# A change to a kernel

A Trainium2 kernel in raw Bass. Each change is traced through the code before it is run; then its result is given, and at the end why.

## The inputs

From the reference program:

~~~python
D_MODEL = 1024
BATCH = 1
SEQ = 128
DEPTH = 2
DEC_BATCH = 1
DEC_SEQ = 1024
PAST_LEN = 128
GRID_W = 64
HEAD_DIM = 64
H_ATTN = 6
KV_ATTN = 2
H_MLSTM = 4
H_NBHD = 6
D_FF = 4 * D_MODEL
Q_BLOCK = 128
MLSTM_CHUNK = 64
NA_ROWS = 8
NA_COLS = 16
ROPE_THETA = 10000.0
EPS = 1e-6
N_MOD = 6
W_ATTN = H_ATTN * HEAD_DIM
W_KV = KV_ATTN * HEAD_DIM
W_MLSTM = H_MLSTM * HEAD_DIM
W_NBHD = H_NBHD * HEAD_DIM
MIX_WIDTH = W_ATTN + W_MLSTM + W_NBHD
N_GATES = 4 * H_MLSTM
IN_SPLITS = (W_ATTN, W_KV, W_KV, W_MLSTM, W_MLSTM, W_MLSTM, W_MLSTM, N_GATES, W_NBHD, W_NBHD, W_NBHD)
IN_WIDTH = sum(IN_SPLITS)
kernel_name = "hybrid_diffusion_gqa_mlstm_natten_step"
~~~

The reference program's inputs, by name, type and shape:

~~~text
x_prompt: float32 [1, 128, 1024]
x_sample: float32 [1, 1024, 1024]
c: float32 [1, 1024]
cache_k_attn: float32 [1, 2, 128, 2, 64]
cache_v_attn: float32 [1, 2, 128, 2, 64]
cache_k_nbhd: float32 [1, 2, 128, 6, 64]
cache_v_nbhd: float32 [1, 2, 128, 6, 64]
state_mlstm_C: float32 [1, 2, 2, 4, 64, 64]
state_mlstm_n: float32 [1, 2, 2, 4, 64]
state_mlstm_m: float32 [1, 2, 2, 4]
c_ctx: float32 [1024]
w_ada: float32 [2, 1024, 6144]
b_ada: float32 [2, 6144]
g_pre_mix: float32 [2, 1024]
g_post_mix: float32 [2, 1024]
g_pre_ffn: float32 [2, 1024]
g_post_ffn: float32 [2, 1024]
w_in: float32 [2, 1024, 2832]
q_norm_attn: float32 [2, 64]
k_norm_attn: float32 [2, 64]
mlstm_gate_bias: float32 [2, 16]
mlstm_out_norm: float32 [2, 4, 64]
nbhd_rel_bias: float32 [2, 6, 15, 31]
w_out: float32 [2, 1024, 1024]
w_ffn_up: float32 [2, 1024, 4096]
w_ffn_down: float32 [2, 4096, 1024]
~~~

## The kernel

This version passes the check below. Parts that the changes do not touch are left out, as marked.

~~~python
from contextlib import ExitStack
import concourse.bass as bass
import concourse.mybir as mybir
import numpy as np
ALU = mybir.AluOpType
ACT = mybir.ActivationFunctionType
AX = mybir.AxisListType
F32 = mybir.dt.float32
F32R = mybir.dt.float32r
P = 128
D = 1024
KD = D // P
# ... lines 13 to 20 left out
HD = 64
# ... lines 22 to 62 left out
def shape_constants():
    f = np.float32
    ident = np.eye(P, dtype=f)
# ... lines 66 to 78 left out
    causal = np.zeros((P, 2, P), f)
    causal[:, 0] = np.where(s[:, None] <= s[None, :], 0, NEG)
    causal[:, 1] = np.where(s[:, None] >= s[None, :], 0, NEG)
    row_select = np.zeros((P, 2, 3, P), f)
    for part in range(2):
        for d in range(2):
            for a in range(3):
                row_select[6 * part + 3 * d + a, d, a] = -1
# ... lines 87 to 101 left out
    return {
        "ident": ident, "cos": cos.copy(), "sin": sin.copy(), "causal": causal,
        "outside": np.where(neighbourhood_tables()[1], 0, NEG).astype(f), "row_select": row_select,
# ... lines 105 to 108 left out
        self.eng, self.sem, self.n = eng, sem, 0
# ... lines 110 to 113 left out
def build(nc, I, O):
    sems = {}
    with ExitStack() as ctx:
        sem_stack = ExitStack()
        dve_step = act_step = pool_step = None
        def sem(name):
            if name not in sems:
                sems[name] = sem_stack.enter_context(nc.semaphore(name))
            return sems[name]
# ... lines 123 to 161 left out
        ident = sb("ident_sb", [P, P])
        causal = sb("causal_sb", [P, 2, P], ctx, F32R)
        row_select = sb("row_select_sb", [P, 2, 3, P], ctx, F32R)
        ident_r = sb("ident_rounded", [P, P], ctx, F32R)
# ... lines 166 to 202 left out
        causal_given = gate_flat[:, 2304:2304 + 2 * P].rearrange("p (d t) -> p d t", d=2)
        select_given = gate_flat[:, 2304 + 2 * P:2304 + 8 * P].rearrange("p (d a n) -> p d a n", d=2, a=3)
# ... lines 205 to 242 left out
        A_PIECES = [(OFF_A + 384,), (OFF_A + 512,)] + [(OFF_A + g * HD, OFF_A + (3 + g) * HD) for g in range(3)]
        B_PIECES = [(OFF_B + o,) for o in (256, 384, 512, 640, 0, 128)]
# ... lines 245 to 255 left out
        for l in range(DEPTH):
# ... lines 257 to 296 left out
            class Modulation:
                QUARTER = D // 4
# ... lines 299 to 317 left out
                def sem(self, name):
                    return sem(f"{self.tag}_{name}")
                def clear_rows(self, pool):
# ... lines 321 to 323 left out
                    pool.sem_inc(self.sem("rows_cleared"), 1)
                def load_rows(self, sp):
# ... lines 326 to 331 left out
                    for v in self.gates:
                        of, n = self.vectors[v]
                        for j in range(4):
                            part = I["g_post"][of:of + 1, n // 3, j * self.QUARTER:(j + 1) * self.QUARTER]
                            sp.dma_start(self.gpost[32 * j:32 * j + 2, n // 3, :], part.to_broadcast([2, self.QUARTER])).then_inc(self.sem("g_post_loaded"), 16)
# ... lines 337 to 356 left out
                def turn_row(self, pe, v):
# ... lines 358 to 360 left out
                    for m in range(2):
                        mm = pe.transpose(self.turned_at[:, m * P:(m + 1) * P], self.row[:, v % 2, m * P:(m + 1) * P], ident[:, :])
                    mm.then_inc(self.sem("turned"), 1)
                def take_row(self, act, v):
# ... lines 365 to 367 left out
                    elif v - 2 in self.gates:
# ... lines 369 to 437 left out
            def attention(tag, units, queries, n_turned, at, n_keys, counts):
# ... lines 439 to 474 left out
                def tensor(pe):
                    def turn_queries(p, i):
                        pe.wait_ge(out_done, p)
                        for m in range(3):
                            mm = pe.transpose(q_turned(p)[:, m, :], mix[:, i - 1, m * P:(m + 1) * P], ident[:, :])
                        mm.then_inc(sem("a_q_turned"), 1)
                    def scores(i):
                        if i == 0:
                            pe.wait_ge(sem("p_evicted"), counts["jobs"] - 1)
                            pe.wait_ge(sem("p_lowered"), counts["split"] - 1)
                            pe.wait_ge(sem("p_turned_copied"), counts["turns"])
                        elif i == 1:
                            pe.wait_ge(sem("p_evicted"), counts["jobs"])
# ... lines 488 to 499 left out
                    def turn(i):
                        pe.wait_ge(exp_done, i + 1)
                        for gi, e, n, a, b in units[i]["groups"]:
                            for k in range(a, b):
                                mm = pe.transpose(PTp(i, k, k + 1), P_sb[:, i % 2, k * P:(k + 1) * P], ident[:, :])
                            mm.then_inc(turned, 1)
                    def apply(p):
# ... lines 507 to 518 left out
                        pe.transpose(rden_p(p), spread[:, p % 2, :, :].rearrange("p j d -> p (j d)"), ident[:, :]).then_inc(rden_turned, 1)
                    scores(0)
                    scores(1)
                    for p in range(nu // 2):
# ... lines 523 to 529 left out
                        elif turned_after(p - 1):
# ... lines 531 to 606 left out
            def strip_attention(tag, units, own):
# ... lines 608 to 629 left out
                def tensor(pe):
# ... lines 631 to 642 left out
                    def turn(i):
# ... lines 644 to 646 left out
                        for k in range(units[i]["n"] // P):
                            mm = pe.transpose(PTp(i)[:, k * P:(k + 1) * P], P_sb[:, i % 4, k * P:(k + 1) * P], ident[:, :])
                        mm.then_inc(turned, 1)
                    def apply(p):
# ... lines 651 to 661 left out
                        pe.transpose(rden_p(p), spread[:, p % 2, :, :].rearrange("p j d -> p (j d)"), ident[:, :]).then_inc(rden_turned, 1)
# ... lines 663 to 719 left out
                        dve_step(dve.reciprocal(rden[:, s:s + 2], den[:, s:s + 2]))
                        if p >= 2:
                            dve.wait_ge(rden_turned, p - 1)
                        dve.tensor_copy(spread[:, p % 2, :, :], rden[:, s:s + 2].unsqueeze(2).to_broadcast([P, 2, HD])).then_inc(rden_spread, 1)
                    def output(p):
                        u = units[2 * p]
                        dve.wait_ge(rden_copied, p + 1)
                        a, b = out_p(p), rden_T[:, p % 2, :]
                        if u["table"] is not None:
                            a, b = (x.rearrange("p (r c) -> p r c", c=STRIP) for x in (a, b))
                        dve.tensor_tensor(u["out"], a, b, ALU.mult).then_inc(out_done, 1)
                    for i in range(4):
                        maximum(i)
                    for p in range(nu // 2):
                        copy(dve, 2 * p + 1)
                        spread_rden(p)
                        for i in (2 * p + 4, 2 * p + 5):
                            if i < nu:
                                maximum(i)
                        if p >= 1:
                            output(p - 1)
                    output(nu // 2 - 1)
                return tensor, scalar, vector
            def project_and_attend():
                pieces = PIECES
                NA, NB = len(A_PIECES), len(B_PIECES)
                jobs = [("piece", p, n) for p in range(NA) for n in range(3)] + [("gates", t, 0) for t in range(NT)]
# ... lines 747 to 752 stand in the diff
                AT_PROMPT_SCORES, AT_PROMPT_TURN, AT_PROMPT_APPLY = 59, 61, 63
                AT_QUERIES = (57, len(jobs) - 3, len(jobs) - 3, len(jobs) - 2, len(jobs) - 1)
                GATES_DONE = 3 * NA + NT
                staged = [q for q, (kind, p, n) in enumerate(jobs) if kind == "piece" and p < NA + NB]
                turned_jobs = [q for q, (kind, p, n) in enumerate(jobs) if kind == "piece" and p < NA + 4]
                C_FIRST = first_job[NA + NB]
                scaled = [NA + NB + c for c in range(9) if c % 3 == 2]
                split_jobs = [q for q, (kind, p, n) in enumerate(jobs) if kind == "piece" and p >= NA + NB and (p - NA - NB) % 3]
                turns, place_of = [], {}
                for q, (kind, p, n) in enumerate(jobs):
                    c = p - NA - NB
                    if q in turned_jobs:
                        turns.append((q + 1, "job", q))
                    elif kind == "piece" and c >= 0 and n == 2 and c % 3 == 0:
                        turns += [(q + 1, "rows", (c // 3, e)) for e in range(3)]
                    elif kind == "piece" and c >= 0 and n == 2 and c % 3 == 1:
                        turns.append((q + 1, "prompt", c // 3))
                for i, (_, what, x) in enumerate(turns):
                    place_of[what, x] = i
                AT_TURN, AT_ENDS, AT_LIMITS, AT_COLUMNS = 32, 34, 36, 41
                AT_LOG, AT_EXP, AT_SIGMOID = 30, 38, C_FIRST
                AT_CTX = (3, 6, 9)
                AT_KEYS = (46, 49, 52, 55)
                KEY_TILES = ((0, 1, 2), (3, 4, 5), (6, 7, 8), (CTX_SLOT,))
                TILES = [PROMPT] + list(range(LAT))
                with ExitStack() as own:
                    og_hi = sb("p_og_hi", [P, KD, 272], own, F32R)
# ... lines 780 to 804 left out
                    def piece(at, *shape):
# ... lines 806 to 809 left out
                    raw_, at = piece(0, NT, 16)
                    raw = raw_.rearrange("p (t g) -> p t g", t=NT)
                    e1_, at = piece(at, NT, 8)
                    e1 = e1_.rearrange("p (t h) -> p t h", t=NT)
                    gates_in, at = piece(at, 2, 2, 64)
                    IG, at = piece(at, P)
                    B_, at = piece(at, P)
                    A_, at = piece(at, P)
                    M_, at = piece(at, P)
                    WI, at = piece(at, P)
                    AE, at = piece(at, P)
                    EM, at = piece(at, P)
                    carry_limit, at = piece(at, P)
                    in_order_, at = piece(at, 4, P)
                    in_order = in_order_.rearrange("p (q s) -> p q s", q=4)
                    MT, at = piece(at, P)
                    ends, at = piece(at, 2)
                    ends_placed, at = piece(at, 2, NT)
                    spread_limit, at = piece(at, NT)
                    row_small, at = piece(at, 8)
                    limit, neg_last, dec = row_small[:, 0:1], row_small[:, 1:2], row_small[:, 2:3]
                    dec_placed, at = piece(at, 4, NT)
                    chunk_small, at = piece(at, 64)
# ... lines 833 to 853 left out
                    counts = {"jobs": len(jobs), "split": len(split_jobs), "turns": len(turns)}
# ... lines 855 to 881 left out
                    def first_loads(sp):
                        sp.dma_start(ident[:, :], I["ident"]).then_inc(sem("first_constants_loaded"), 16)
# ... lines 884 to 893 left out
                        for t, k in ((causal_given, "causal"), (select_given, "row_select"), (chunk_tables[:, :], "chunk_tables")):
                            sp.dma_start(t, I[k]).then_inc(sem("constants_loaded"), 16)
                        sp.wait_ge(sem("in_turned"), NT)
                    def first_tensor(pe):
                        pe.wait_ge(sem("first_constants_loaded"), 32)
                        pe.wait_ge(sem("cond_ready"), 1)
                        for t in range(NT):
                            pe.wait_ge(sem("in_normed"), t + 1)
                            if t >= 2:
                                pe.wait_ge(sem("in_copied_dve"), t - 1)
                                pe.wait_ge(sem("in_copied_act"), t - 1)
                            for k in range(KD):
                                mm = pe.transpose(x_turned(t, k // 4)[:, k % 4, :], x[:, t, k * P:(k + 1) * P], ident[:, :])
                            mm.then_inc(sem("in_turned"), 1)
                            if t >= 6:
                                mods.multiply_piece(pe, t - 6)
                        for v in range(2):
                            for k in range(KD):
                                if v * KD + k >= 3:
                                    mods.multiply_piece(pe, v * KD + k)
                                if v == 1 and k == 3:
                                    mods.turn_row(pe, 0)
                            mods.add_bias(pe, v)
                        mods.turn_row(pe, 1)
                    def first_scalar(act):
                        act.dma_start(condT[:, :, :], I["condT"]).then_inc(sem("cond_loaded"), 16)
                        act.wait_ge(sem("cond_loaded"), 16)
                        act.activation(cond_e[:, :, :], condT[:, :, 0:2], ACT.Exp, scale=-1.0).then_inc(sem("cond_exp"), 1)
                        act.wait_ge(sem("small_cleared"), 1)
                        for t in range(NT + 2):
                            if t < NT:
                                act.wait_ge(sem(f"in_x_loaded{t}"), 16)
                                act_step(act.activation(junk, x[:, t, :], ACT.Square, accum_out=ssq[:, t:t + 1]))
                                act.sem_inc(sem("in_squared"), 1)
                            if t >= 2:
                                act.wait_ge(sem("in_turned"), t - 1)
# ... lines 930 to 942 stand in the diff
                                    i = act.activation(src[:, a:z], src[:, a:z], ACT.Identity, bias=shift, scale=scale)
                            i.then_inc(sem("in_high"), 1)
                    def first_pool(pool):
                        pool_step(pool.memset(small[:, :], 0.0))
                        pool.sem_inc(sem("small_cleared"), 1)
                        pool_step(pool.memset(minus_half[:, :], -0.5))
                        pool_step(pool.memset(ones[:, :], 1.0))
                        mods.clear_rows(pool)
                        for t in range(NT):
                            pool.wait_ge(sem("in_squared"), t + 1)
                            pool_step(pool.tensor_scalar(rstd[:, t:t + 1], ssq[:, t:t + 1], 1.0 / D, EPS, ALU.mult, ALU.add))
                            pool.tensor_tensor(rstd[:, t:t + 1], rstd[:, t:t + 1], minus_half[:, 0:1], ALU.pow).then_inc(sem("in_rstd"), 1)
                    def first_vector(dve):
                        dve.wait_ge(sem("cond_exp"), 1)
                        dve_step(dve.tensor_scalar(cond_e[:, :, :], cond_e[:, :, :], 1.0, None, ALU.add))
                        dve_step(dve.reciprocal(cond_e[:, :, :], cond_e[:, :, :]))
                        dve.tensor_tensor(condT[:, :, 0:2], condT[:, :, 0:2], cond_e[:, :, :], ALU.mult).then_inc(sem("cond_ready"), 1)
                        for t in range(NT + 2):
                            if t < NT:
                                dve.wait_ge(sem("in_rstd"), t + 1)
                                dve.tensor_scalar(x[:, t, :], x[:, t, :], rstd[:, t:t + 1], None, ALU.mult).then_inc(sem("in_normed"), 1)
                            if t >= 2:
                                dve.wait_ge(sem("in_turned"), t - 1)
                                dve.tensor_copy(given_tile(t - 2, 0), x_turned(t - 2, 0)).then_inc(sem("in_copied_dve"), 1)
                        mods.take_turned_whole(dve, 0)
                        mods.take_turned_whole(dve, 1)
                        for n in range(3):
# ... lines 970 to 976 stand in the diff
                                dve.tensor_tensor(lo(n)[:, k, :], src, hi[:, k, n * CW:(n + 1) * CW].bitcast(F32), ALU.subtract).then_inc(sem("in_low"), 1)
                        dve.wait_ge(sem("constants_loaded"), 3 * 16)
                        dve_step(dve.tensor_copy(ident_r[:, :], ident[:, :]))
                        dve_step(dve.tensor_copy(causal[:, :, :], causal_given))
                        dve_step(dve.tensor_copy(row_select[:, :, :, :], select_given))
                        dve.sem_inc(sem("constants_rounded"), 1)
                    def bank(q, n):
                        return ps[:, q % 4, 0:n]
                    def turned_to(i):
                        return ps[:, 4 + i % 2, 0:CW]
                    def stage_of(q):
                        return stage[:, staged.index(q) % 4, :]
                    def keeps_columns(p):
                        return NA <= p < NA + 2 or NA + 4 <= p < NA + NB
                    def stage_stores_before(x):
                        return sum(1 for y in range(x % 4, x, 4) if keeps_columns(jobs[staged[y]][1]))
                    def in_strips(to, tokens, n):
                        latents = to[:, 0:LAT * P].rearrange("p (s r c) -> p r s c", r=ROWS, c=STRIP)[:, 6 * n:min(6 * n + 6, ROWS)]
                        n_lat = 384 if n < 2 else 256
                        parts = [(latents, tokens[:, 0:n_lat].rearrange("p (r s c) -> p r s c", s=LAT, c=STRIP))]
                        return parts + ([(to[:, LAT * P:TOK], tokens[:, 256:384])] if n == 2 else [])
                    with nc.Block() as block:
                        @block.sync
                        def _(sp):
                            def store_job(q):
                                p, n = jobs[q][1:]
                                cc, x = slice(n * CW, (n + 1) * CW), staged.index(q)
                                if keeps_columns(p):
                                    sp.wait_ge(sem("p_evicted"), q + 1)
                                    to = b_kT_dram[p - NA] if p < NA + 2 else b_qT_dram[p - NA - 4]
                                    sp.dma_start(to[:, cc], stage_of(q)).then_inc(sem(f"p_stage_stored{x % 4}"), 16)
                                if p < NA + 4:
                                    i = turned_jobs.index(q)
                                    sp.wait_ge(sem("p_turned_copied"), i + 1)
                                    to = (b_k_dram if p < NA + 2 else b_v_dram)[:, 3 * n:3 * n + 3, (p - NA) % 2 * P:(p - NA) % 2 * P + P]
                                    sp.dma_start(to, stage_t[:, i % 3, :].rearrange("t (a c) -> t a c", a=3)).then_inc(sem(f"p_turned_stored{i % 3}"), 16)
                            def store_piece(p):
                                if NA <= p < NA + NB:
                                    for n in range(3):
                                        store_job(first_job[p] + n)
                                elif p >= NA + NB:
                                    c = p - NA - NB
# ... lines 1019 to 1047 left out
                            for p in range(len(pieces)):
# ... lines 1049 to 1060 left out
                                if p == NA + NB + 6:
                                    sp.wait_ge(sem("b_output_gate"), NT)
                                    sp.dma_start(og_dram.rearrange("p (t n) -> p t n", t=NT), OG[:, :, 0:256]).then_inc(sem("p_og_stored"), 16)
                                if p == NA + NB + 2:
# ... lines 1065 to 1068 left out
                                    for d in range(2):
                                        sp.dma_start(O["new_m"][l, d], m_out[32 * d:32 * d + 4, PROMPT:NT]).then_inc(sem("p_rest_stored"), 16)
                                        for part, rows in enumerate((MT_high, MT_low)):
                                            sp.dma_start(stabiliser_dram[part, d].rearrange("t h s -> (t h) s"), rows[64 * d:64 * d + 36, :].bitcast(F32)).then_inc(sem("p_rest_stored"), 16)
# ... lines 1073 to 1076 left out
                            for s in range(4):
                                sp.wait_ge(sem(f"p_stage_stored{s}"), 16 * sum(1 for x, q in enumerate(staged) if x % 4 == s and keeps_columns(jobs[q][1])))
                            for s in range(3):
                                sp.wait_ge(sem(f"p_turned_stored{s}"), 16 * sum(1 for i in range(3 * NA, len(turned_jobs)) if i % 3 == s))
# ... lines 1081 to 1093 left out
                        def _(pe):
# ... lines 1095 to 1122 left out
                            def turn(i, what, x):
# ... lines 1124 to 1128 left out
                                elif what == "rows":
                                    pair, e = x
                                    c = 3 * pair
                                    pe.wait_ge(sem("p_evicted"), last_job[NA + NB + c] + 1)
# ... lines 1133 to 1136 left out
                                for m, block_ in enumerate(blocks):
                                    mm = pe.transpose(turned_to(i)[:, m * P:(m + 1) * P], block_, ident[:, :])
                                mm.then_inc(sem("p_turned"), 1)
                            def turn_context(pair):
# ... lines 1141 to 1144 left out
                                pe.transpose(ps[:, 6, 0:P], ctx_k[:, pair, :], ident[:, :]).then_inc(sem("c_ctx_turned"), 1)
                            def turn_keys(e):
                                if e >= 2:
                                    pe.wait_ge(sem("a_keys_low"), e - 1)
                                elif e == 0:
# ... lines 1150 to 1152 left out
                                for m, t in enumerate(KEY_TILES[e]):
                                    a = a_ctx_k if t == CTX_SLOT else mix[:, t, 384:512]
                                    mm = pe.transpose(ps[:, 6 + e % 2, m * P:(m + 1) * P], a, ident[:, :])
                                mm.then_inc(sem("a_keys_turned"), 1)
                            def turn_gates():
                                pe.wait_ge(sem("b_gates_ready"), 1)
                                for i in range(2):
                                    mm = pe.transpose(ps[:, 6, i * P:(i + 1) * P], gates_in[:, i * P:(i + 1) * P], ident[:, :])
# ... lines 1161 to 1167 left out
                            def turn_columns():
                                pe.wait_ge(sem("b_rows_ready"), 1)
                                for q in range(4):
                                    pe.transpose(ps[:, 6, q * P:(q + 1) * P], in_order[:, q, :], ident[:, :])
# ... lines 1172 to 1176 left out
                            def turn_queries(i):
# ... lines 1178 to 1181 left out
                                elif i <= 2:
                                    pe.wait_ge(sem("prompt_out_done"), 1)
                                for m in range(3):
                                    mm = pe.transpose(ps[:, 6 + i % 2, m * P:(m + 1) * P], mix[:, TILES[i], m * P:(m + 1) * P], ident[:, :])
# ... lines 1186 to 1195 left out
                            def prompt_turn():
                                pe.wait_ge(sem("prompt_exp_done"), 1)
                                for u in range(6):
                                    mm = pe.transpose(prompt_S(u), prompt_P[:, u, :], ident[:, :])
                                mm.then_inc(sem("prompt_probs_turned"), 1)
                            def prompt_apply():
# ... lines 1202 to 1206 left out
                                for g_ in range(3):
                                    mm = pe.transpose(prompt_bank(1)[:, g_, :], prompt_spread[:, g_, :, :].rearrange("p j d -> p (j d)"), ident[:, :])
# ... lines 1209 to 1211 left out
                            for q, (kind, p, n) in enumerate(jobs):
# ... lines 1213 to 1225 left out
                                elif q == AT_ENDS:
                                    gather_ends()
                                elif q == AT_LIMITS:
                                    spread_limits()
                                elif q == AT_COLUMNS:
# ... lines 1231 to 1233 left out
                                elif q == AT_PROMPT_TURN:
                                    prompt_turn()
                                elif q == AT_PROMPT_APPLY:
# ... lines 1237 to 1242 left out
                        def _(act):
                            def piece_high(p):
                                if p >= 3:
                                    act.wait_ge(sem(f"p_loaded{p % 3}"), 16 * projection_loads(p))
                                elif l == 0:
# ... lines 1248 to 1253 left out
                            def evict(q, kind, p, n):
# ... lines 1255 to 1257 left out
                                elif p < NA + NB:
# ... lines 1259 to 1263 left out
                                    act.mul(stage_of(q), bank(q, CW), SCALE if NA <= p < NA + 2 else 1.0).then_inc(sem("p_evicted"), 1)
                                else:
                                    c = p - NA - NB
# ... lines 1267 to 1269 left out
                                    elif n == 0 and c == 0:
                                        for x in range(4):
                                            act.wait_ge(sem(f"p_stage_stored{x}"), 16 * sum(1 for y, j in enumerate(staged) if y % 4 == x and keeps_columns(jobs[j][1])))
                                        for x in range(3):
                                            act.wait_ge(sem(f"p_turned_stored{x}"), 16 * sum(1 for i in range(3 * NA, len(turned_jobs)) if i % 3 == x))
                                    elif n == 0:
# ... lines 1276 to 1284 left out
                            def take_turned(i, what, x):
# ... lines 1286 to 1297 left out
                                _, p, n = jobs[x]
                                tiles = slice(3 * n, 3 * n + 3)
                                if p == 0:
                                    to = mix[:, tiles, 384:512]
                                elif p == 1:
                                    if l == 0 and n == 0:
                                        act.wait_ge(sem("constants_rounded"), 1)
                                    to = a_V[:, tiles, :]
                                elif p < NA:
                                    to = mix[:, tiles, (p - 2) * P:(p - 1) * P]
                                else:
                                    before = sum(1 for y in range(3 * NA, i) if y % 3 == i % 3)
                                    if before:
                                        act.wait_ge(sem(f"p_turned_stored{i % 3}"), 16 * before)
                                    to = stage_t[:, i % 3, :].rearrange("t (a c) -> t a c", a=3)
                                act.copy(to, rows).then_inc(sem("p_turned_copied"), 1)
                            def keys_high(e):
                                act.wait_ge(sem("a_keys_turned"), e + 1)
                                n = len(KEY_TILES[e]) * P
                                at = KEY_TILES[e][0] * P
                                high_parts(act, ps[:, 6 + e % 2, 0:n], k=a_KH[:, :, at:at + n]).then_inc(sem("a_keys_high"), 1)
                            def queries_high(i):
                                act.wait_ge(sem("a_q_turned"), i + 1)
                                high_parts(act, ps[:, 6 + i % 2, 0:384].rearrange("p (m n) -> p m n", m=3), q=queries(i)).then_inc(sem("a_q_high"), 1)
                            def gates_high():
                                act.wait_ge(sem("og_loaded"), 16)
                                act.copy(og_hi[:, :, :], og_raw).then_inc(sem("og_hi"), 1)
                            if l == 0:
                                first_scalar(act)
# ... lines 1327 to 1344 stand in the diff
                                    if at == q:
                                        take_turned(i, what, x)
                                if q in AT_CTX:
                                    pair = AT_CTX.index(q)
                                    act.wait_ge(sem("c_ctx_turned"), pair + 1)
                                    act.copy(ctx_hi[:, pair, :], ps[:, 6, 0:P]).then_inc(sem("c_ctx_high"), 1)
                                if q in AT_KEYS:
                                    keys_high(AT_KEYS.index(q))
                                for i, at in enumerate(AT_QUERIES):
                                    if at == q:
                                        if i:
                                            act.wait_ge(sem("p_projected"), LO0_FREE)
                                        queries_high(i)
                                if q == AT_PROMPT_SCORES:
                                    act.wait_ge(sem("prompt_max_ready"), 1)
                                    act.wait_ge(sem("b_columns_copied"), 1)
                                    for u in range(6):
                                        a = act.activation(prompt_P[:, u, :], prompt_S(u), ACT.Exp, bias=prompt_nmax[:, u:u + 1],
                                                           accum_out=prompt_den[:, u:u + 1])
                                    a.then_inc(sem("prompt_exp_done"), 1)
                                elif q == AT_PROMPT_TURN:
                                    act.wait_ge(sem("prompt_probs_turned"), 1)
                                    act.copy(prompt_PT[:, 0:3, :], prompt_bank(0)).then_inc(sem("prompt_probsT_copied_act"), 1)
                                elif q == AT_PROMPT_APPLY:
                                    act.wait_ge(sem("prompt_applied"), 1)
                                    act.copy(prompt_rden_T, prompt_bank(1)).then_inc(sem("prompt_rden_copied"), 1)
                                if q == AT_LOG:
                                    act.wait_ge(sem("b_gate_abs"), 1)
                                    act_step(act.activation(e1, e1, ACT.Exp, scale=-1.0))
                                    act.activation(e1, e1, ACT.Ln, bias=1.0).then_inc(sem("b_gate_ln"), 1)
                                elif q == AT_EXP:
                                    act.wait_ge(sem("b_arguments"), 1)
                                    act.activation(WI, M_, ACT.Exp, scale=-1.0, bias=limit)
                                    act.activation(AE, A_, ACT.Exp, bias=neg_last)
                                    act.activation(EM, EM, ACT.Exp)
                                    act.activation(dec, dec, ACT.Exp).then_inc(sem("b_exponentials"), 1)
                                elif AT_SIGMOID <= q < AT_SIGMOID + NT:
                                    t = q - AT_SIGMOID
                                    act.activation(OG[:, t, 0:256], OG[:, t, 0:256], ACT.Exp, scale=-1.0).then_inc(sem("b_sigmoid_exp"), 1)
                            attend_scalar(act)
                        @block.gpsimd
                        def _(pool):
                            def piece_low(p):
                                pool.wait_ge(sem("piece_hi"), p + 1)
                                if p >= 2:
                                    pool.wait_ge(sem("p_projected"), last_job[p - 2] + 1)
                                pool.tensor_tensor(w_lo[:, p % 2, :], w_raw[:, p % 3, :], w_hi[:, p % 2, :].bitcast(F32), ALU.subtract).then_inc(sem("piece_lo"), 1)
                            def scale_query(p):
                                pool.wait_ge(sem(f"p_loaded{p % 3}"), 16 * projection_loads(p))
                                slot = w_raw[:, p % 3, :]
                                pool_step(pool.tensor_scalar(slot, slot, SCALE, None, ALU.mult))
                                pool.sem_inc(sem("p_w_scaled"), 1)
                            if l == 0:
                                first_pool(pool)
                            piece_low(0)
                            piece_low(1)
                            pool.wait_ge(sem("og_hi"), 1)
                            pool_step(pool.tensor_tensor(og_lo[:, :, :], og_raw, og_hi[:, :, :].bitcast(F32), ALU.subtract))
                            pool.sem_inc(sem("og_lo"), 1)
                            pool_step(pool.memset(gates_in, 0.0))
                            pool_step(pool.memset(chunk_small, 0.0))
                            pool_step(pool.memset(carry_limit, 1e38))
                            pool.sem_inc(sem("b_gates_cleared"), 1)
                            for p in range(2, NA + 2):
                                piece_low(p)
                            pool.wait_ge(sem("a_rotary_loaded"), 32)
                            for t in range(NT + 2):
                                if 2 <= t < LAT + 2:
                                    u = t - 2
                                    if u >= 2:
                                        pool.wait_ge(sem("a_rotated"), u - 1)
                                    pool.wait_ge(sem("a_normed"), u + 1)
                                    pool.tensor_tensor(r1[:, u % 2, :].rearrange("p (h d) -> p h d", d=HD), mix[:, u, 0:512].rearrange("p (h d) -> p h d", d=HD),
                                                       cos[:, u:u + 1, :].to_broadcast([P, 8, HD]), ALU.mult).then_inc(sem("a_cosines_applied"), 1)
                                if t < NT:
                                    pool.wait_ge(sem("p_turned_copied"), 3 * NA - 2 + t // 3)
                                    if t >= 2:
                                        pool.wait_ge(sem("a_squares_summed"), t - 1)
                                    pool.tensor_tensor(sq[:, t % 2, :], mix[:, t, 0:512], mix[:, t, 0:512], ALU.mult).then_inc(sem("a_squared"), 1)
                                if 1 <= t <= NT:
                                    u = t - 1
                                    pool.wait_ge(sem("a_squares_summed"), t)
                                    pool_step(pool.tensor_scalar(rs[:, u, :], ss[:, u, :], 1.0 / HD, EPS, ALU.mult, ALU.add))
                                    pool.tensor_tensor(rs[:, u, :], rs[:, u, :], minus_half[:, 0:8], ALU.pow).then_inc(sem("a_rstd"), 1)
                                if t == NT - 2:
                                    piece_low(NA + 2)
                            for p in range(NA + 3, len(pieces)):
                                if p + 1 in scaled:
                                    scale_query(p + 1)
                                piece_low(p)
                                if p == NA + NB + 4:
                                    pool.wait_ge(sem("piece_lo"), p + 1)
                                    pool.wait_ge(sem("a_rotated"), NT)
                                    clear_low(pool, a_KL)
                                    pool.sem_inc(sem("a_low_cleared"), 1)
# ... lines 1440 to 1443 left out
                            pool.sem_inc(sem("prompt_out_copied"), 1)
# ... lines 1445 to 1449 left out
                        def _(dve):
# ... lines 1451 to 1455 left out
                            def norm_and_rotate(t):
# ... lines 1457 to 1462 left out
                                if t == PROMPT:
                                    dve.sem_inc(sem("a_rotated"), 1)
                                    return
                                q16 = HD // 4
                                for part in range(2):
                                    src = Z.rearrange("p (h f s d) -> p h f s d", f=2, s=2, d=q16)[:, :, :, 1 - part, :]
                                    dst = r2.rearrange("p (h f s d) -> p h f s d", f=2, s=2, d=q16)[:, :, :, part, :]
                                    tab = sin[:, t:t + 1, :].rearrange("p a (f s d) -> p a f s d", f=2, s=2)[:, :, :, part, :]
# ... lines 1471 to 1473 left out
                                dve.sem_inc(sem("a_rotated"), 1)
# ... lines 1475 to 1490 left out
                            dve.sem_inc(sem("b_gate_abs"), 1)
# ... lines 1492 to 1500 left out
                            dve.sem_inc(sem("b_gates_ready"), 1)
# ... lines 1502 to 1512 left out
                            dve.sem_inc(sem("b_ends_ready"), 1)
# ... lines 1514 to 1520 left out
                            dve.sem_inc(sem("b_limits_ready"), 1)
# ... lines 1522 to 1529 left out
                            dve.sem_inc(sem("b_arguments"), 1)
# ... lines 1531 to 1536 left out
                            dve.sem_inc(sem("b_stabiliser_done"), 1)
# ... lines 1538 to 1542 left out
                            dve.sem_inc(sem("b_rows_ready"), 1)
# ... lines 1544 to 1553 left out
                            dve.sem_inc(sem("b_columns_copied"), 1)
                            def lower(q):
                                _, p, n = jobs[q]
                                c = p - NA - NB
# ... lines 1558 to 1565 left out
                            def output_gate(t):
# ... lines 1567 to 1571 left out
                                dve.sem_inc(sem("b_output_gate"), 1)
                            for q in range(C_FIRST, len(jobs)):
# ... lines 1574 to 1587 left out
                                elif q == AT_PROMPT_TURN:
# ... lines 1589 to 1593 left out
                                elif q == AT_PROMPT_APPLY:
# ... lines 1595 to 1601 left out
            def mixer_c():
                with ExitStack() as own:
# ... lines 1604 to 1626 left out
                    with nc.Block() as block:
# ... lines 1628 to 1631 left out
                        def _(pool):
                            clear_low(pool, c_sets[1][2])
                            pool.sem_inc(sem("c_low_cleared"), 1)
# ... lines 1635 to 1641 left out
                            pool.sem_inc(sem("m_rows_cleared"), 1)
                            pool.wait_ge(out_done, 18)
                            pool_step(pool.memset(b_state, 0.0))
                            pool.sem_inc(sem("b_state_cleared"), 1)
# ... lines 1646 to 1672 left out
            def mixer_b():
                with ExitStack() as own:
# ... lines 1675 to 1704 left out
                    with nc.Block() as block:
                        @block.tensor
                        def _(pe):
                            def scores(i):
# ... lines 1709 to 1717 left out
                                pe.matmul(ps[:, 2, :].rearrange("p (h t) -> p h t", h=4), ident_r[:, :], causal[:, d:d + 1, :].to_broadcast([P, 4, P]), start=True, stop=False)
                                pe.matmul(ps[:, 2, :], row_select[:, d, t // 3, :], m_rows[:, t % 3, :], start=False, stop=True).then_inc(sem("b_masked"), 1)
# ... lines 1720 to 1767 left out
                        def _(act):
                            def square_sums(i):
# ... lines 1770 to 1774 left out
                                for h in range(4):
                                    part = slice(h * HD, (h + 1) * HD)
                                    a = act.activation(squares[:, n % 2, part], mix_b[:, t, part], ACT.Square, accum_out=ss[:, t, h:h + 1])
                                a.then_inc(sem("b_out_summed"), 1)
                            for i, (d, t, c) in enumerate(work):
# ... lines 1780 to 1795 left out
                                elif q == 0 and v - 1 in mods.columns:
# ... lines 1797 to 1904 left out
            def tail():
# ... lines 1906 to 1941 left out
                with ExitStack() as own:
# ... lines 1943 to 1962 left out
                    with nc.Block() as block:
                        @block.sync
                        def _(sp):
# ... lines 1966 to 1976 left out
                            def load_piece(i):
# ... lines 1978 to 1985 left out
                                elif up_at(i) is not None:
# ... lines 1987 to 2017 left out
                        def _(pe):
                            def turn_b(t):
                                if t >= 2:
                                    pe.wait_ge(sem("mix_lo"), t - 1)
                                for k in range(2):
                                    mm = pe.transpose(turned_b(t)[:, k, :], mix_b[:, t, k * P:(k + 1) * P], ident[:, :])
                                mm.then_inc(sem("mix_b_turned"), 1)
                            def turn(u, r):
# ... lines 2026 to 2028 left out
                                elif u == 0:
                                    pe.wait_ge(sem("mix_lo"), NT)
                                elif u < 3 and r == 0:
                                    pe.wait_ge(sem("modulated0"), u)
                                elif u < 3 or r == 0:
# ... lines 2034 to 2036 left out
                                for k in range(4 * r, 4 * r + 4):
                                    mm = pe.transpose(turned_to(u, r, k), y[:, u % 3, k * P:(k + 1) * P], ident[:, :])
# ... lines 2039 to 2092 left out
                            def last_down():
# ... lines 2094 to 2107 left out
                                pe.sem_inc(sem("piece_done"), 2)
# ... lines 2109 to 2125 left out
                        def _(act):
# ... lines 2127 to 2146 left out
                            def take_sums(u):
# ... lines 2148 to 2154 left out
                                elif e >= 1:
                                    act.wait_ge(sem("x_new"), u - 2)
                                act.copy(y[:, i, 0:512], ps[:, 2 * i, :]).then_inc(sem("sum_taken0"), 1)
                            def squares_y(u):
# ... lines 2159 to 2161 left out
                                act.sem_inc(sem("y_squares"), 1)
                            def squares_x(u):
                                act.wait_ge(sem("x_new"), u + 1)
                                act_step(act.activation(junk, x[:, u % 3, :], ACT.Square, accum_out=ssq2[:, u:u + 1]))
                                act.sem_inc(sem("x_squares"), 1)
# ... lines 2167 to 2207 left out
                        def _(pool):
                            def piece_low(i):
                                pool.wait_ge(sem("piece_hi"), i + 1)
                                if i >= 3:
                                    pool.wait_ge(sem("piece_done"), i - 2)
                                pool.tensor_tensor(w_lo[:, i % 3, :], raw[:, i % 3, :], w_hi[:, i % 3, :].bitcast(F32), ALU.subtract).then_inc(sem("piece_lo"), 1)
# ... lines 2214 to 2217 left out
                            piece_low(0)
                            piece_low(1)
                            for s in range(STEPS):
                                if s + 2 < N_PIECES:
                                    piece_low(s + 2)
# ... lines 2223 to 2356 left out
~~~

## The check

Each version is built for the chip and then run in the instruction-level simulator with its race detector on. The run must end, and the outputs must be finite and agree with the reference within bounds. A version can fail by a data race, a semaphore race, a deadlock, NaN or inf, wrong values, a read of memory that it has not written, or a refusal by the build. The simulator fills memory that was never written with NaN and refuses most reads of bytes that still belong to an earlier tile. The race detector takes semaphore waits and drains, with what follows from them, as order. Queue order serves between TensorE's matmuls and transposes, except in the row-tile case below; on another engine it does not order a compute instruction's write after an earlier compute instruction's read, whatever the distance. It also counts as data races, when nothing orders them, two engines on one PSUM bank and 32-partition quadrant, reads included; two matmuls from different row tiles of one tiling mode into one bank and quadrant; and two Pool instructions in which different Q7 cores both read or both write the same 16 partitions, the cores being counted from each operand's start partition. A wait on an engine's compute instruction covers its earlier compute instructions. Most reads of SBUF or PSUM bytes last written under another tensor's name are refused, padding included.

## Change 1, to the kernel above

~~~diff
--- before.py
+++ after.py
@@ -747,6 +747,8 @@
                 jobs += [("piece", p, n) for p in range(NA, len(pieces) - 2) for n in range(3)]
                 KEY_PIECE, QUERY_PIECE = len(pieces) - 2, len(pieces) - 1
                 jobs += [("piece", p, n) for p, n in ((KEY_PIECE, 0), (KEY_PIECE, 1), (QUERY_PIECE, 0), (QUERY_PIECE, 1), (KEY_PIECE, 2), (QUERY_PIECE, 2))]
+                if l == 0:
+                    jobs[0:6] = [("piece", p, n) for n in range(3) for p in range(2)]
                 first_job = [jobs.index(("piece", p, 0)) for p in range(len(pieces))]
                 last_job = [jobs.index(("piece", p, 2)) for p in range(len(pieces))]
                 LO0_FREE = jobs.index(("piece", QUERY_PIECE, 0)) + 1
@@ -930,13 +932,13 @@
                                 act.copy(given_tile(t - 2, 1), x_turned(t - 2, 1)).then_inc(sem("in_copied_act"), 1)
                         mods.take_row(act, 0)
                         mods.take_row(act, 1)
-                    def first_high(act, n):
-                        for k in range(KD):
+                    def first_high(act, n, part):
+                        for k in range(4 * part, 4 * part + 4):
                             src = given(n)[:, k, :]
                             for a, z, c in streams(n):
                                 scale, shift = modT[:, 1, k, c:c + 1], modT[:, 0, k, c:c + 1]
                                 i = act.activation(hi[:, k, n * CW + a:n * CW + z], src[:, a:z], ACT.Identity, bias=shift, scale=scale)
-                            if k % 4 == 3:
+                            if k % 2:
                                 act_step(i)
                                 for a, z, c in streams(n):
                                     scale, shift = modT[:, 1, k, c:c + 1], modT[:, 0, k, c:c + 1]
@@ -970,7 +972,7 @@
                             for k in range(KD):
                                 src = given(n)[:, k, :]
                                 dve.wait_ge(sem("in_high"), n * KD + k + 1)
-                                if k % 4 < 3:
+                                if k % 2 == 0:
                                     for a, z, c in streams(n):
                                         i = dve.tensor_scalar(src[:, a:z], src[:, a:z], modT[:, 1, k, c:c + 1], modT[:, 0, k, c:c + 1], ALU.mult, ALU.add)
                                     dve_step(i)
@@ -1327,18 +1329,18 @@
                             piece_high(0)
                             if l == 0:
                                 act.wait_ge(mods.sem("turned_taken"), 2)
-                                first_high(act, 0)
+                                first_high(act, 0, 0)
                             piece_high(1)
                             if l == 0:
-                                first_high(act, 1)
+                                first_high(act, 0, 1)
                             else:
                                 gates_high()
                             for q, (kind, p, n) in enumerate(jobs):
+                                if l == 0 and q < 4:
+                                    first_high(act, 1 + q // 2, q % 2)
+                                elif l == 0 and q == 6:
+                                    gates_high()
                                 evict(q, kind, p, n)
-                                if l == 0 and q == 0:
-                                    first_high(act, 2)
-                                elif l == 0 and q == 3:
-                                    gates_high()
                                 if kind == "piece" and n == 2 and p + 2 < len(pieces):
                                     piece_high(p + 2)
                                 for i, (at, what, x) in enumerate(turns):
~~~

### Trace

Step 1. The hunks in order.
- Job list: at l == 0, `jobs[0:6]` is rewritten from piece-major to strip-major for pieces 0 and 1. This feeds `first_job`, `last_job`, `staged`, `turned_jobs` and `turns`.
- `first_high(act, n, part)`: one call now does four values of k instead of eight. ScalarE's in-place rewrite of `src` moves from `k % 4 == 3` to odd k. It touches `hi`, `given(n)` and `in_high`.
- `first_vector`: VectorE's in-place rewrite moves from `k % 4 < 3` to even k.
- ScalarE loop: `first_high(0, 0)` and `first_high(0, 1)` surround `piece_high(1)`. Then `first_high(act, 1 + q // 2, q % 2)` runs before `evict` for q = 0..3. `gates_high()` moves from after `evict(3)` to before `evict(6)`.

Step 2. The new job order. NA is 5, because `A_PIECES` has two single entries and three pairs. The first six jobs were (0,0), (0,1), (0,2), (1,0), (1,1), (1,2), as (p, n).
The comprehension iterates n outermost, so they become job 0 = (0,0), 1 = (1,0), 2 = (0,1), 3 = (1,1), 4 = (0,2), 5 = (1,2).
The length stays six, so every later index and the AT_ constants keep their place. `first_job[0]` is 0, `first_job[1]` is 1, `last_job[0]` is 4 and `last_job[1]` is 5. Layer 1 is unchanged.

Step 3. The split of the in-place rewrite. Is every k rewritten exactly once?
ScalarE writes `hi` from `src` for every k, and for odd k does `act_step(i)` and then rewrites `src` before `i.then_inc(sem("in_high"), 1)`. VectorE waits `in_high >= n * KD + k + 1`, rewrites `src` only under `if k % 2 == 0`, does `dve_step(i)`, and subtracts.
Even k goes to VectorE and odd k to ScalarE, with no overlap or gap. VectorE's write to an even k follows ScalarE's read of that k through the semaphore. The two conditions are complementary.

Step 4. The count of `in_high`. One `first_high` call adds four.
The order of calls is (0,0), (0,1) before the loop; (1,0) at q = 0; (1,1) at q = 1; (2,0) at q = 2; (2,1) at q = 3. The running totals are 4, 8, 12, 16, 20, 24. Increments come in the same n, k order that VectorE waits for, so the values mean the right tiles. The total 24 is first reached at q = 3.

Step 5. What sits on the ScalarE queue between these calls? At each q the loop does `first_high`, `evict`, perhaps `piece_high`, and then
`for i, (at, what, x) in enumerate(turns): if at == q: take_turned(i, what, x)`.
Entries come from `turns.append((q + 1, "job", q))`, and `turned_jobs` takes every piece with p < NA + 4, so jobs 0 to 5 are all there. Turn i for job i is taken at q = i + 1.

q = 0: `first_high(1, 0)`, `evict(0)`, no turn. Job 0 needs strip 0 of `hi` and `lo`, with `in_high` already at 8.

q = 1: `first_high(1, 1)`, `evict(1)`, `take_turned(0, "job", 0)`. `jobs[0]` has p = 0, so `to = mix[:, tiles, 384:512]`, without the constants wait.

q = 2: `first_high(2, 0)` brings `in_high` to 20. `evict(2)` needs strip 1, whose sixteenth `in_high` came at q = 1. Then `take_turned(1, "job", 1)`: `jobs[1]` is now ("piece", 1, 0), so the branch `elif p == 1:` is entered with l == 0 and n == 0, and ScalarE executes `act.wait_ge(sem("constants_rounded"), 1)`.

Step 6. Who signals `constants_rounded`? The printed increment is `dve.sem_inc(sem("constants_rounded"), 1)` at the end of `first_vector`. It stands after the loop `for n in range(3):`, at the loop's own indentation, so VectorE must first finish all 24 (n, k) trips.
Trip (2, 4) waits `in_high >= 2 * 8 + 4 + 1 = 21`. ScalarE has issued only 20 increments when it reaches its wait. The twenty-first belongs to `first_high(act, 2, 1)` at q = 3, later on the same ScalarE queue.
The Trainium skill's PSUM page gives ScalarE and VectorE strict FIFO queues, so the q = 3 work cannot pass the blocked wait.

Step 7. Can any other path break the cycle? The only printed increments of `in_high` are in `first_high`, and both semaphores are single names shared by all engines. Only ScalarE's q = 3 call supplies values 21 to 24.
In the code before, piece 1 strip 0 was job 3, its turn was taken at q = 4, and `first_high(act, 2)` had run at q = 0. All 24 increments therefore preceded the wait.
Now ScalarE waits for VectorE at (2, 4), and VectorE waits for ScalarE at q = 3. Lines 1286 to 1297 at the head of `take_turned` are left out, but the printed tail with the wait is the path that writes the "job" copies, and `a_V` for p == 1 is written only there.

Step 8. Could something stop the run earlier? Job 1 needs piece 1's high and low parts before q = 2. `piece_high(1)` is before the loop, and Pool's `piece_low(0)` and `piece_low(1)` come before its wait on `og_hi`, so both are available. No earlier hang shows.
The moved `gates_high()` at q = 6 signals `og_hi`, which Pool needs before `piece_low(2)`. Piece 2 starts at job 6, and `gates_high` comes before `evict(6)`, so that move alone does not close a cycle. It is never reached in any case.

Step 9. The other readers of the order. `store_job` finds its turn with `turned_jobs.index(q)` and is called only for p >= NA, beyond the reordered six. Pool's square waits use `p_turned_copied >= 3 * NA - 2 + t // 3`, that is 13 to 15, which covers all of jobs 0 to 11. These hold.
The operands of `first_high` keep their engines and memories, so no build refusal is visible.

Step 10. Weighing. The split of work and the index changes are consistent. The cycle from steps 5 to 7 needs no particular timing: ScalarE stops at q = 2 with `in_high` at 20, VectorE stops at 21, and `constants_rounded` stays at zero. TensorE, Pool and the DMA queue then starve behind them. The forecast is a hang in layer 0, met on every schedule, with no fault seen before it.

Verdict before the run: it deadlocks (chance of passing: 3 in 100).

### Result

The version deadlocked.

~~~text
DeadlockException: Deadlock detected!
simulate(): machine quiescent with 53 timeline(s) still parked — deadlock:
  core 0 I-146: parked on SemWait { wait: SyncWait { sync_type: semaphore, id: 147, ant_name: Some("piece_lo"), wait_mode: sem_ge_imm, wait_value: Some(3), wait_reg: None }, receive_overhead_ns: 0 }
  core 0 I-4300: parked on SemWait { wait: SyncWait { sync_type: semaphore, id: 218, ant_name: Some("constants_rounded"), wait_mode: sem_ge_imm, wait_value: Some(1), wait_reg: None }, receive_overhead_ns: 8 }
  core 0 I-5201: parked on SemWait { wait: SyncWait { sync_type: semaphore, id: 220, ant_name: Some("og_hi"), wait_mode: sem_ge_imm, wait_value: Some(1), wait_reg: None }, receive_overhead_ns: 35 }
[cut]
~~~

## Trying a fix

Steps 6 and 7 found this cycle: I-4300, parked on `constants_rounded` >= 1, is ScalarE's wait at q = 2, with `in_high` at 20. Pool's `og_hi` wait (I-5201) follows. A repair must issue all 24 increments before that wait; the message is cut.

~~~diff
--- before.py
+++ after.py
@@ -1337,6 +1337,7 @@
                                 gates_high()
                             for q, (kind, p, n) in enumerate(jobs):
-                                if l == 0 and q < 4:
-                                    first_high(act, 1 + q // 2, q % 2)
+                                if l == 0 and q < 3:
+                                    for part in ((0,), (1,), (0, 1))[q]:
+                                        first_high(act, 1 + q // 2, part)
                                 elif l == 0 and q == 6:
                                     gates_high()
~~~

At q = 2 both halves of strip 2 now precede `take_turned(1, "job", 1)`, so `in_high` reaches 24 and VectorE can finish and signal `constants_rounded`. Its wait still covers all VectorE's reads, as before. The strip-major order, the even and odd split and the later `gates_high` stay. The remaining risk is a fault first reached after q = 2: the `gates_high` move at q = 6, or left-out TensorE waits that assume piece-major order. Chance of passing: 84 in 100.

The patched version passed the check.

The run confirms that no deadlock remains, with `gates_high()` at q = 6, which no run tested alone; the patched version was not run on a chip. The patch cures the cycle and gives up the interleave of `evict(2)` between strip 2's halves. "A repair must issue all 24 increments" is too strong: signalling `constants_rounded` earlier on VectorE would also break the cycle, though whether that keeps the write to `a_V` safe rests on left-out lines. The forecast's left-out TensorE waits remain unseen.

## Why change 1 failed

A wait on an in-order queue hangs if its signaller needs an increment issued behind it on that same queue. The rule comes from the code's own semaphores, together with the skill page on PSUM, which gives ScalarE and VectorE strict FIFO queues. In the earlier kernel the wait came at q = 4, and `first_high(act, 2)` had run at q = 0. A chip would hang too (not run).

The trace in hindsight. The forecast was right. Steps 5 to 7 decided it, and they hold. Step 8 leans on left-out lines for the loads and the high parts of pieces 0 and 1, and step 7 on the left-out head of `take_turned`. The failing run settles the latter doubt, since a wait on `constants_rounded` is indeed parked. The printed part of the message does not show VectorE's wait for `in_high` to reach 21; that half of the cycle rests on the code and on the patch that passed. The patched version, which keeps `gates_high()` at q = 6, agrees with step 8 that this move closes no cycle; the move was not run alone.

To carry over. When a job list is reordered, or a producer's calls are spread between the jobs on one in-order queue, recompute at which trip each wait now falls, and count whether the increments that its signaller needs from that queue were issued earlier on it.
